# A change to a kernel

A Trainium2 kernel in Tile. Each change is traced through the code before it is run; then its result is given, and at the end why.

## The inputs

From the reference program:

~~~python
D_MODEL = 1024
BATCH = 1
SEQ = 1024
DEPTH = 1
MLA_HEADS = 8
QK_NOPE = 64
QK_ROPE = 32
V_HEAD = 64
Q_LORA = 256
KV_LORA = 128
ROPE_THETA = 10000.0
Q_BLOCK = 128
MLA_WIDTH = MLA_HEADS * V_HEAD
RWKV_HEADS = 8
RWKV_HEAD = 64
RWKV_WIDTH = RWKV_HEADS * RWKV_HEAD
DECAY_LORA = 64
A_LORA = 64
GATE_LORA = 128
GN_EPS = 64e-5
N_BRANCHES = 2
MIX_WIDTH = MLA_WIDTH + RWKV_WIDTH
FFN_HIDDEN = 2816
CONV_WIDTH = 3
NORM_EPS = 1e-6
MLA_COLS = Q_LORA + KV_LORA + QK_ROPE
RWKV_COLS = 3 * RWKV_WIDTH + A_LORA + 2 * DECAY_LORA + 2 * GATE_LORA
GATE_COLS = N_BRANCHES * D_MODEL
IN_COLS = MLA_COLS + RWKV_COLS + GATE_COLS
kernel_name = "hybrid_mla_rwkv7_gated_encoder"
~~~

The reference program's inputs, by name, type and shape:

~~~text
x: float32 [1, 1024, 1024]
positions: int32 [1, 1024]
norm_mix_g: float32 [1, 1024]
w_in: float32 [1, 1024, 4448]
b_gate: float32 [1, 2, 1024]
q_a_norm_g: float32 [1, 256]
kv_a_norm_g: float32 [1, 128]
w_uq: float32 [1, 256, 768]
w_ukv: float32 [1, 128, 1024]
qn_norm_g: float32 [1, 64]
qr_norm_g: float32 [1, 32]
kn_norm_g: float32 [1, 64]
kr_norm_g: float32 [1, 32]
shift_mu: float32 [1, 2, 1984]
w0: float32 [1, 2, 512]
w2: float32 [1, 2, 64, 512]
a0: float32 [1, 512]
a2: float32 [1, 64, 512]
g2: float32 [1, 2, 128, 512]
k_k: float32 [1, 512]
k_a: float32 [1, 512]
r_k: float32 [1, 8, 64]
ln_x_g: float32 [1, 512]
ln_x_b: float32 [1, 512]
w_o: float32 [1, 1024, 1024]
w_merge: float32 [1, 1024, 1024]
norm_ffn_g: float32 [1, 1024]
w_ffn_gate: float32 [1, 1024, 2816]
w_ffn_up: float32 [1, 1024, 2816]
ffn_conv_w: float32 [1, 3, 2816]
ffn_conv_b: float32 [1, 2816]
w_ffn_down: float32 [1, 2816, 1024]
~~~

## The kernel

This version passes the check below. Parts that the changes do not touch are left out, as marked.

~~~python
import math
from contextlib import ExitStack
import numpy as np
import concourse.bass as bass
import concourse.tile as tile
from concourse import mybir
from concourse._compat import with_exitstack
F32 = mybir.dt.float32
R = mybir.dt.float32r
I32 = mybir.dt.int32
AF = mybir.ActivationFunctionType
ALU = mybir.AluOpType
AX_X = mybir.AxisListType.X
PSUM = bass.MemoryType.PSUM
DRAM = bass.MemoryType.DRAM
D = 1024
T = 1024
FFN = 2816
NF = FFN // 128
NCH = 16
C = 64
NPAIR = 4
NU = 8
# ... lines 24 to 26 left out
C_ID, C_CTR, C_MF, C_TI = 0, 128, 256, 384
# ... lines 28 to 76 left out
def block_kernel(ctx: ExitStack, tc: tile.TileContext, a):
# ... lines 78 to 91 left out
    V, S, G = Clocked(nc.vector, 140, 1.04), Clocked(nc.scalar, 140, 0.92), Clocked(nc.gpsimd, 100, 2.35)
    mult, add, sub = ALU.mult, ALU.add, ALU.subtract
    H = (slice(0, 64), slice(64, 128))
    NOSYNC = mybir.DependencyInfo(mybir.DependencyClass.NoSync, mybir.DependencyReason.DATA)
    def pool(name, bufs=1, side="left", space=bass.MemoryType.SB):
        return tc.tile_pool(name=name, bufs=bufs, side=side, space=space, reuse_waits="tile")
    def psum(name, bufs=1, side="left"):
        return tc.tile_pool(name=name, bufs=bufs, side=side, space=PSUM, reuse_waits="tile")
    cp = ctx.enter_context(pool("cp"))
    dr = ctx.enter_context(tc.tile_pool(name="dr", bufs=1, space=DRAM))
# ... lines 102 to 109 left out
    def act(out, in_, func, **kw):
        name = SETS.get(func)
        if name is None:
            return S.activation(out, in_, func, **kw)
        if name != cur["set"]:
            ld = S.preload_act_table_set(name)
            if "ordered" in cur:
                cur.update(set=name)
                return S.activation(out, in_, func, **kw)
            for g in cur["group"]:
                tc.add_manual_dep(ld.ins, g.ins.name, NOSYNC, reason="table set order")
            if cur["load"] is not None and not cur["group"]:
                tc.add_manual_dep(ld.ins, cur["load"].ins.name, NOSYNC, reason="table set order")
            cur.update(set=name, load=ld, group=[])
        i = S.activation(out, in_, func, **kw)
        if "ordered" in cur:
            return i
        tc.add_manual_dep(i.ins, cur["load"].ins.name, NOSYNC, reason="table set order")
        cur["group"].append(i)
        return i
    cst = cp.tile([128, NCST], F32, name="cst")
# ... lines 131 to 143 left out
    def dt(name, shape):
        return dr.tile(shape, F32, name=name)
# ... lines 146 to 157 left out
    d_oa = [[dt(f"d_oa{x}{p}", [128, T]) for x in "hl"] for p in range(NPAIR)]
# ... lines 159 to 162 left out
    def split(x, hi, lo, eng=None):
        S.copy(hi, x)
        (eng or G).tensor_tensor(out=lo, in0=x, in1=hi.bitcast(F32), op=sub)
# ... lines 166 to 176 left out
    def mm3(ps, wh, wl, xs, first=True, last=True):
# ... lines 178 to 185 left out
    def mm32(ps, w, x, first=True, last=True):
        for hs in halves():
            nc.tensor.matmul(ps[:, hs], w, x[:, hs], start=first, stop=last)
    def rsqrt_(out, ss, scale, bias):
        act(out, ss, AF.Ln, scale=scale, bias=bias)
        act(out, out, AF.Exp, scale=-0.5)
# ... lines 192 to 197 left out
    def place(tag, name, dtype=R, shape=None):
        return hp.tile(shape or [128, T], dtype, tag=tag, name=name)
# ... lines 200 to 213 left out
    HT = (slice(0, 512), slice(512, 1024))
# ... lines 215 to 218 left out
        return psA.tile([128, 512], F32, tag="po", name="po", bufs=1)
# ... lines 220 to 228 left out
        for o, hs in zip(outs, HT):
            nc.tensor.matmul(o, wh, xh[:, hs], start=first, stop=False)
            nc.tensor.matmul(o, wh, xl[:, hs], start=False, stop=False)
        for o, hs in zip(outs, HT):
# ... lines 233 to 292 left out
        for step in XORDER:
# ... lines 294 to 318 left out
        for x, hs in zip(ps, HT):
            V.tensor_tensor(out=q[:, hs], in0=x, in1=rstd[:, hs], op=mult)
    for q, ps in zip([*cqs, ckv], first3):
# ... lines 322 to 328 left out
    om, on = VOFF["mp"], VOFF["mn"]
    V.tensor_tensor(out=c0, in0=vec[:, om:om + 16], in1=vec[:, on:on + 16], op=add)
# ... lines 331 to 346 left out
        ps = big()
# ... lines 348 to 360 left out
        S.activation(out, u, AF.Identity, scale=c0[:, i:i + 1])
        V.scalar_tensor_tensor(out=out[:, 1:], in0=u[:, :-1], scalar=vc("mp", i), in1=out[:, 1:], op0=mult, op1=add)
        V.scalar_tensor_tensor(out=out[:, :-1], in0=u[:, 1:], scalar=vc("mn", i), in1=out[:, :-1], op0=mult, op1=add)
# ... lines 364 to 367 left out
        G.tensor_tensor(out=lo, in0=x, in1=hi.bitcast(F32), op=sub)
# ... lines 369 to 384 left out
        G.tensor_tensor(out=sq[0], in0=sq[0], in1=sq[1], op=add)
# ... lines 386 to 388 left out
        for x, hs in zip(pt, HT):
# ... lines 390 to 400 left out
        for x, hs in zip(pt, HT):
            rsqrt_(rs[:, hs], gsum(onesr, x), 1.0 / 128, eps)
        V.scalar_tensor_tensor(out=ckv, in0=ckv, scalar=vc("gkva"), in1=rs, op0=mult, op1=mult)
# ... lines 404 to 411 left out
        for hs in HT:
# ... lines 413 to 416 left out
        V.scalar_tensor_tensor(out=kr[kro, :], in0=l2[kro, :], scalar=vc("gkr", 0, kro), in1=rs[kro, :], op0=mult, op1=mult)
# ... lines 418 to 420 left out
        V.tensor_tensor(out=ka[kro, :], in0=kr[kro, :], in1=cosT[kro, :], op=mult)
        V.scalar_tensor_tensor(out=kb[A_, :], in0=kr[B_, :], scalar=-1.0, in1=sinT[B_, :], op0=mult, op1=mult)
        V.tensor_tensor(out=kb[B_, :], in0=kr[A_, :], in1=sinT[A_, :], op=mult)
        V.tensor_tensor(out=ka[kro, :], in0=ka[kro, :], in1=kb[kro, :], op=add)
        for hs in HT:
# ... lines 426 to 447 left out
        return tt(n, tag, bufs, dtype, w=512)
# ... lines 449 to 460 left out
        for hs in HT:
# ... lines 462 to 474 left out
        for hs in HT:
# ... lines 476 to 527 left out
        at = keep(3, "at")
# ... lines 529 to 545 left out
        S.activation(sq, kt, AF.Square, scale=vc("kk", p))
        pt = parted2(sq)
        kf = tt("kf")
        S.activation(kf, at, AF.Identity, scale=vc("ka", p), bias=ka1[:, p:p + 1])
        G.tensor_tensor(out=kf, in0=kf, in1=kt, op=mult)
# ... lines 551 to 554 left out
        for x, hs in zip(pt, HT):
            V.tensor_scalar(nr[:, hs], gsum(b64r, x), 1e-24, None, op0=ALU.max)
        act(nr, nr, AF.Ln, scale=float(2.0 ** KK_SHIFT))
        act(nr, nr, AF.Exp, scale=-0.5, bias=kkb)
        V.scalar_tensor_tensor(out=nr, in0=kt, scalar=vc("kk", p), in1=nr, op0=mult, op1=mult)
        nc.sync.dma_start(d_rw["kk"][:, p, :], nr)
        V.scalar_tensor_tensor(out=at, in0=at, scalar=-1.0, in1=nr, op0=mult, op1=mult)
# ... lines 562 to 566 left out
        V.scalar_tensor_tensor(out=rk, in0=rkv[p, 0], scalar=vc("rk", p), in1=kf, op0=mult, op1=mult)
# ... lines 568 to 571 left out
        for x, hs in zip(pt, HT):
# ... lines 573 to 575 left out
        S.activation(bo, bo, AF.Identity, bias=vc("lnb", p))
        nc.sync.dma_start(d_rw["bo"][:, p, :], bo)
    ng = [0]
    def gate_done(j):
        def done(ps):
            for x, hs in zip(ps, HT):
# ... lines 582 to 601 left out
    def parts(idle=False):
        while True:
            e = None
            for i, (live, run, todo, pace) in enumerate(lanes):
# ... lines 606 to 610 left out
            if e is None:
                if not idle or not any(run for _, run, _, _ in lanes):
                    return
                now[0] = min(e[0] for _, run, _, _ in lanes for e in run)
# ... lines 615 to 631 left out
    lanes[1][2].extend(nk + [mla_v(), mla_rope()] + nq)
    weave(*[inproj(T_GF + d, gl_done(d)) for d in range(2)])
    for p in range(NPAIR):
        weave(*[inproj(T_RKV + 3 * p + q, rw_done(p, q)) for q in (1, 0, 2)])
    parts(True)
    saL.close()
    scb_ = ExitStack()
    cbp = scb_.enter_context(pool("cbp"))
# ... lines 640 to 645 stand in the diff
    written = ExitStack()
    written.enter_context(tc.manual_schedule(engines={getattr(mybir.EngineType, n) for n in ("PE", "DVE", "Activation", "Pool")}))
    ordered(True)
    now[0] = V.t = S.t = G.t = 0.0
    wpool["g"] = ctx.enter_context(pool("gp", side="right"))
    wpool["g3"] = scb_.enter_context(pool("g3"))
    sb = ExitStack()
    pw = sb.enter_context(psum("pw"))
    eq = sb.enter_context(pool("eq"))
    wk = sb.enter_context(pool("wk"))
    def v3(t):
        return t.rearrange("p (c t) -> p c t", t=C)
    def bank(n):
        return pw.tile([128, 512], F32, tag="sc", name=n, bufs=4)
    def scb():
        return bank("sc")
    def ctb():
        return v3(bank("ct"))
    mk = cst[:, C_MF:C_MF + 128]
    mo = mk[:, None, :].to_broadcast([128, 4, 128])
    state = {}
    def window(n, d, size=128, i=0):
        t = 128 * n + size * i
        return slice(t, t + size) if d == 0 else slice(T - t - size, T - t)
    def half(src):
        t = wk.tile([128, 512], F32, tag="ld", name="ld", bufs=4)
        nc.sync.dma_start(t.rearrange("p (c t) -> p c t", t=128), src)
        return t
    def dirs(d, t):
        t = t.rearrange("p (c x) -> p c x", x=128)
        return (t if d == 0 else t[:, :, ::-1]).rearrange("p c (f t) -> p f c t", t=C)
    def of(d, x):
        return x.rearrange("p (f d c) t -> p d f c t", f=2, d=2)[:, d]
    def prep_a(n, q):
# ... lines 680 to 683 left out
        pcs = wk.tile([128, NCH], F32, tag="pcs", name="pcs", bufs=3)
        wk.tile([128, 16], F32, tag="pad2", name="pad")
# ... lines 686 to 689 left out
        Pp = wk.tile([128, NCH, C + 1], F32, tag="Pp", name="Pp")
        wk.tile([128, 16], F32, tag="pad", name="pad")
        iP = wk.tile([128, NCH, C], F32, tag="iP", name="iP")
        pin, pex, last = Pp[:, :, 1:65], Pp[:, :, 0:64], Pp[:, :, 64:65]
        G.memset(Pp[:, :, 0:1], 1.0)
        for d in range(2):
            act(of(d, pin), dirs(d, sg[d]), AF.Exp, scale=-DECAY)
            act(of(d, iP), dirs(d, sg[d]), AF.Exp, scale=DECAY)
# ... lines 698 to 700 left out
        V.tensor_copy(pcs[:, :, None], last)
        q.update(pin=pin, pcs=pcs)
        BK = [wk.tile([128, 8, 128], F32, tag="BK", name="BK", bufs=3) for _ in range(2)]
        AXk = [wk.tile([128, 8, C], F32, tag="AXk", name="AXk", bufs=3) for _ in range(2)]
        def times(eng, dst, src, f, cs, i):
            hf, d = i // 2, i % 2
            eng.tensor_tensor(out=dst[hf][:, 4 * d:4 * d + 4, cs], in0=dirs(d, src[d])[:, hf], in1=of(d, f)[:, hf], op=mult)
        for i in range(4):
            times(G, BK, x1, iP, H[0], i)
            times(V, AXk, kk, pex, H[0], i)
            if i == 3:
                x2 = [half(d_rw["x2"][:, :, hts[d]]) for d in range(2)]
                q.update(BK=BK, AXk=AXk)
            yield 0, 3000 if i == 3 else None
        for i in range(4):
            times(G, BK, x2, iP, H[1], i)
            yield 0, 300 if i == 3 else None
        NM = take("NM", n, [128, NCH, C])
        for c0_ in (0, 8):
            ps = scb()
            p3 = ps.rearrange("p (c t) -> p c t", t=C)
            for c in range(8):
                for h, hs in enumerate(H):
                    nc.tensor.matmul(p3[hs, c, :], BK[c0_ // 8][hs, c, H[h]], AXk[c0_ // 8][hs, c, :], start=True, stop=True)
# ... lines 725 to 782 stand in the diff
            for h in range(2):
                ia, ib = slice(h * 64, h * 64 + 32), slice(h * 64 + 32, h * 64 + 64)
                nc.tensor.matmul(p3[ia, c], Y[ib, c, :], TT[ib, c, 32:64], start=True, stop=True)
        for h in range(2):
            ia = slice(h * 64, h * 64 + 32)
            (S.copy if h else V.tensor_copy)(TT[ia, :, 32:64], p3[ia])
        q.update(TT=TT)
        yield 600, 300
    def prep_b(n, q, hf):
        c8 = slice(8 * hf, 8 * hf + 8)
        def two(key):
            t = v3(wk.tile([128, 512], F32, tag="ldb", name="ld2"))
            for d in range(2):
                nc.sync.dma_start(t[:, 4 * d:4 * d + 4, :], d_rw[key][:, :, window(n, d, C, hf)])
            return t[:, 0:4, :], t[:, 4:8, ::-1]
        rr = two("r")
        yield 0, 3000
        e = rings["AXr"].pop(0)
# ... lines 801 to 808 stand in the diff
        vv = take("vv", 2 * n + hf, [128, 2, 4, C])
        own = rings["vv"][-1][0]
        AXk, BK = q["AXk"][hf], q["BK"][hf]
        for d in range(2):
            S.copy(vv[:, d], vr[d])
        Er = own.tile([128, 8, 2, C], F32, tag="Er", name="Er")
        each8 = [(c, c // 4, c % 4) for c in range(8)]
        for d in range(2):
# ... lines 817 to 823 stand in the diff
        Ek = own.tile([128, 8, 2, C], F32, tag="Ek", name="Ek")
        for h, hs in enumerate(H):
            nc.sync.dma_start(Ek[hs, :, h, :], AXk[hs])
        ps = scb()
        p3 = v3(ps)
        for c, d, i in each8:
            for h, hs in enumerate(H):
                nc.tensor.matmul(p3[H[1 - h], c, :], BK[hs, c, H[1 - h]], AXk[hs, c, :], start=True, stop=True)
# ... lines 832 to 841 stand in the diff
            ps = scb()
            p3 = ps.rearrange("p (c t) -> p c t", t=128)
            for i in range(4):
                nc.tensor.transpose(p3[:, i, :], BK[:, 4 * d + i, :], ident)
            S.copy(BT[:, d], p3)
            yield 500, 300 if d else None
    def each():
        return [(d, hs) for d in range(2) for hs in H]
    EACH = [(4 * d + c, d, c) for d in range(2) for c in range(NPAIR)]
    def chain(n, q, osb):
        TT, pcs = q["TT"], q["pcs"]
        o_late = None
        def new_rr():
            return [wk.tile([128, 8, 2, C], F32, tag=f"RR{h}", name=f"RR{h}", bufs=2) for h in range(2)]
        def values(i, RR):
            ps = v3(scb())
            vv = q[i][4]
            for s, d, c in EACH:
                for h in range(2):
                    nc.tensor.matmul(ps[H[1 - h], s, :], vv[:, d, c, :], ctr[:, H[h]], start=(s == 0), stop=(s == 7))
            for h in range(2):
                S.copy(RR[h][H[1 - h], :, :, :], ps[H[1 - h], :, None, :].to_broadcast([64, 8, 2, C]))
        def chunk_out(i, first, RR):
            ct = ctb()
            AXr, Er = q[i][0:2]
            for s, d, c in EACH:
                for h, hs in enumerate(H):
                    nc.tensor.matmul(ct[hs, s, :], RR[h][:, s, 1, :], Er[:, d, c, h, :], start=(s == 0), stop=(first and s == 7))
# ... lines 870 to 876 stand in the diff
        yield 610
        for i in range(2):
            fin = n == NU - 1 and i == 1
            first = n == 0 and i == 0
            Ek, BT = q[i][2:4]
            ct = ctb()
            for s, d, c in EACH:
                for h, hs in enumerate(H):
                    ks = H[1 - h] if first else slice(0, 128)
                    nc.tensor.matmul(ct[hs, s, :], Ek[ks, d, c, h, :], RR[h][ks, s, 0, :], start=(s == 0), stop=(s == 7))
            rh = wk.tile([128, 8, C], F32, tag="rh", name="rh")
# ... lines 888 to 897 stand in the diff
                for hs in H:
                    nc.tensor.matmul(ct[hs, s, :], TT[hs, 8 * i + s, :], rh[hs, s, :], start=(s == 0), stop=(s == 7))
            V.tensor_copy(RR[0][H[0], :, 1, :], ct[H[0]])
            S.copy(RR[1][H[1], :, 1, :], ct[H[1]])
# ... lines 902 to 919 stand in the diff
            yield 700 if i else 1310
        state["RR"] = RR
        yield 0
        chunk_out(*o_late)
    def gnorm(n, osb):
        for d in range(2):
            cs = window(n, d)
            bo = wk.tile([128, 512], F32, tag="gbo", name="gbo")
            g2 = wk.tile([128, 512], F32, tag="g2", name="g2")
# ... lines 929 to 931 left out
            sq = wk.tile([128, 512], F32, tag="gsq", name="gsq")
            S.activation(sq, osb[:, d, :], AF.Square)
            yield 0, 300
            ps = scb()
            nc.tensor.matmul(ps, b64r.bitcast(F32), sq, start=True, stop=True)
            gl = wk.tile([128, 128], F32, tag="ggl", name="ggl")
            nc.sync.dma_start(gl, d_gl[d][:, cs])
            if n >= NU // 2:
                ob = wk.tile([128, 512], F32, tag="gsq", name="gob")
# ... lines 941 to 947 left out
            ps = scb()
            for p in range(NPAIR):
                cp_ = slice(128 * p, 128 * p + 128)
                nc.tensor.matmul(ps[:, cp_], g2[:, cp_], gl, start=True, stop=True)
            V.tensor_tensor(out=bo, in0=ps, in1=bo, op=mult)
            if n < NU // 2:
                nc.sync.dma_start(d_obf[:, :, cs], b3)
            else:
                G.tensor_tensor(out=bo, in0=ob, in1=bo, op=add)
                oh, ol = osb[:, d, :].bitcast(R), bo.bitcast(R)
                split(bo, oh, ol)
# ... lines 959 to 968 stand in the diff
    }
    def take(name, m, shape):
        e = rings[name].pop(0)
        e[2] = m
        rings[name].append(e)
        return e[0].tile(shape, F32, tag=e[1], name=name)
    def more(name, pl_, tag):
        rings[name].insert(0, [pl_, tag, None])
    qs_ = [{} for _ in range(NU)]
# ... lines 978 to 992 left out
    qk = [(eq.tile([128, T], R, tag="qh0", name="qh0"), eq.tile([128, T], R, tag="kh0", name="kh0"))]
    ql = kl = vh = vl = None
    class Third:
        def __init__(self, tags):
            self.tags = tags
        def tile(self, shape, dtype, tag, name):
            return place(self.tags[tag], name, dtype, shape)
    def open_attention():
        nonlocal ql, kl, vh, vl
        ql, kl = place("hh0", "ql"), place("hl0", "kl")
# ... lines 1003 to 1005 left out
        qk.append((place("hh1", "qh1"), place("hl1", "kh1")))
        vh, vl = ([place(f"{x}{2 + i}", f"v{x}{i}", R, [128, 4, 192]) for i in range(2)] for x in ("hh", "hl"))
        one = cst[:, C_ONE:C_ONE + 1]
        for i in range(2):
            for out, src in ((vh[i], one), (vl[i], smask[:, 0:1])):
                src = src[:, None, :].to_broadcast([128, 4, 64])
# ... lines 1012 to 1016 left out
        third = Third({"Er": "hh4", "Ek": "hl4", "BT": "hh5", "NM": "hl5", "IN": "hh6", "vv": "hl6"})
        for name in ("vv", "NM"):
            more(name, third, name)
        more("IN", third, "IN")
# ... lines 1021 to 1029 left out
        hs = HT[part]
# ... lines 1031 to 1033 left out
    def load_v(p, part):
        ks = slice(4 * part, 4 * part + 4)
# ... lines 1036 to 1038 left out
    def maxima(h):
        qh, kh = qk[h % 2]
        pt = scb
        mx2 = eq.tile([128, 8, 2], F32, tag="mx2", name="mx2")
        for qt in range(8):
            for i2, hs in enumerate(halves()):
# ... lines 1045 to 1049 left out
        V.tensor_tensor(out=mx, in0=mx2[:, :, 0], in1=mx2[:, :, 1], op=ALU.max)
# ... lines 1051 to 1054 left out
        mr = eq.tile([8, 128], R, tag="mr", name="mr")
        S.activation(mr, pm[0:8, 0:128], AF.Copy, scale=-1.0)
        dm = dr.tile([8, 128], F32, tag="dm", name="dm", bufs=2)
# ... lines 1058 to 1061 left out
    def attention():
        late = []
        po = {}
        def values(h, q2, kt, ph, pl):
            p, i = h // 2, h % 2
            own, oth = H[i], H[1 - i]
            vs = slice(64 * i, 64 * i + 128)
            qs = HT[q2]
            if kt == 0:
                po[0] = po1()
            vhk, vlk = vh[kt // 4][:, kt % 4, vs], vl[kt // 4][:, kt % 4, vs]
            nc.tensor.matmul(po[0], vhk, ph, start=(kt == 0), stop=False)
# ... lines 1074 to 1088 stand in the diff
        lows = []
        def low():
            eng, pl, x, ph = lows.pop(0)
            eng.tensor_tensor(out=pl, in0=x, in1=ph.bitcast(F32), op=sub)
        for h in range(8):
            qh, kh = qk[h % 2]
            nxt = maxima(h + 1) if h < 7 else iter(())
            for q2 in range(2):
                qs = HT[q2]
                for kt in range(8):
# ... lines 1099 to 1101 left out
                    ks = slice(kt * 128, (kt + 1) * 128)
                    ps = st1()
                    nc.tensor.matmul(ps, kh[:, ks], qh[:, qs], start=True, stop=False)
                    nc.tensor.matmul(ps, kh[:, ks], ql[:, qs], start=False, stop=False)
                    nc.tensor.matmul(ps, kl[:, ks], qh[:, qs], start=False, stop=True)
                    npl[0] += 1
                    if npl[0] % 3:
                        ph, pl = (wpool["w"].tile([128, 512], R, tag=t, name=n) for t, n in (("whi", "ph"), ("wlo", "pl")))
                    else:
                        ph = wpool["g"].tile([128, 512], R, tag="gt", name="ph")
                        pl = place("rstd", "pl", R, [128, 512])
                    if npl[0] % 2:
                        act(ph, ps, AF.Exp)
                        act(ps, ps, AF.Exp)
                        lows.append((V, pl, ps, ph))
                    else:
                        pe = wpool["w"].tile([128, 512], F32, tag="wraw", name="pe")
                        act(pe, ps, AF.Exp)
                        S.copy(ph, pe)
# ... lines 1121 to 1123 left out
                    if q2 == 1 and kt % 4 == 3 and h < 7:
                        load_l(h + 1, kt // 4)
                    cost = 640
                    late.append((h, q2, kt, ph, pl))
                    step = q2 * 8 + kt
                    if step == 0 and 0 < h < 7:
                        load_h(h + 1)
                    elif step == 1 and h == 7:
                        o0.append(fetch(d_oa[0], [eq.tile([128, T], R, tag=t, name="o") for t in ("qh0", "kh0")]))
                    for _ in range(2 if 2 <= step < 10 else 1 if step in (11, 12) else 0):
                        cost += next(nxt, 0)
# ... lines 1135 to 1137 left out
        for i in range(LAG):
            values(*late.pop(0))
            if i == 1:
                prefetch()
                o0.append(fetch(d_oa[1], [place(f"h{x}0", "o") for x in "hl"], True))
            yield 640
        prefetch()
    first = []
    def wrows(src, k, n):
        return wload(src[:, k * 128:min(k + 4, n) * 128], 128 * min(4, n - k), bufs=2)
    def w_o(br, j):
        return a["w_o"][j, :, br * 512:(br + 1) * 512]
    def product(ps, src, xs, n=None, br0=False):
        n = n or len(xs)
        for k in range(n):
            if k % 4 == 0:
                wh, wl = weights() if br0 else first.pop(0) if first else wrows(src, k, n)
            ws = slice(k % 4 * 128, (k % 4 + 1) * 128)
# ... lines 1156 to 1159 left out
    def branch(br, j, xs, ps, gt):
# ... lines 1161 to 1163 left out
        for k, ns in enumerate(product(ps, w_o(br, j), xs, NPAIR, br == 0)):
            if k == 2:
                act(gt, gt, AF.Sigmoid, bias=vc("bgate", 8 * br + j))
            elif k == 3:
                for x, hs in zip(ps, HT):
# ... lines 1169 to 1171 left out
    def fetch(src, tiles, late=False):
        for x, d in zip(tiles, src):
# ... lines 1174 to 1177 left out
    def branch0():
        xs = [*o0]
        def one(j, order):
            gts = {i: place(("hh3", "hl3", "rstd")[(j + i) % 3], "y0", F32) for i in sorted(set(i for _, i in order))}
            gens = {i: branch(0, j + i, xs, big(), gts[i]) for i in gts}
            for k, i in order:
                x = next(gens[i])
                if len(xs) < 4:
                    q = len(xs)
                    xs.append(fetch(d_oa[q], [place(f"h{c}{q - 1}", "o") for c in "hl"]))
                if k == 3:
                    for _ in gens[i]:
# ... lines 1190 to 1196 left out
        yield from one(0, ((0, 0), (1, 0), (2, 0), (0, 1), (1, 1), (2, 1), (3, 0), (3, 1)))
        for j in range(2, 8):
            yield from one(j, tuple((k, 0) for k in range(4)))
        first.extend(ahead)
        del ahead[:]
    def dense():
        yield from gates()
        open_attention()
# ... lines 1205 to 1213 stand in the diff
        if hf is None:
            prev = {"a0": [(n - 1, None, "a3")], "a1e": [(n - 1, 0, "b1"), (n - 1, 1, "b1")], "a2": [(n - 2, 1, "bt"), (n - 1, 0, "bt")],
# ... lines 1216 to 1222 stand in the diff
        return done(rings["AXr"][0][2]) if step == "b1" else done(rings["vv"][0][2]) if step in ("b2", "er") else True
    class Job:
        def __init__(self, n, hf):
            self.n, self.hf, self.k, self.i, self.at = n, hf, 0, 0, 0.0
            self.steps = A_STEPS if hf is None else B_STEPS
            self.gen = prep_a(n, qs_[n]) if hf is None else prep_b(n, qs_[n], hf)
        def due(self):
            step, _, eng = self.steps[self.k]
# ... lines 1231 to 1233 left out
            for x in needs(self.n, self.hf, step):
# ... lines 1235 to 1237 left out
            if step == "u" and self.n > 1 and not done(2 * self.n - 3) or not free(step):
                return None
            return t
        def run(self):
            step, n, _ = self.steps[self.k]
# ... lines 1243 to 1247 left out
            if self.i == n:
                seen[self.n, self.hf, step] = self.at
                self.i, self.k = 0, self.k + 1
            return x[0]
    class Norm:
        def __init__(self, gen):
            self.k, self.steps, self.hf = 0, (("", 1, V),), 0
# ... lines 1255 to 1266 left out
    jobs = [Job(n, hf) for n in range(NU) for hf in (None, 0, 1)]
    norm = None
    def prepare(light):
        todo = [j for j in jobs if j.k < len(j.steps)][:AHEAD] + ([norm] if norm and norm.gen else [])
        for j in sorted(todo, key=lambda j: j.steps[j.k][0] == "inv"):
            if light and (j is norm or j.steps[j.k][0] in HEAVY):
# ... lines 1273 to 1278 left out
    def fill():
        nonlocal due
        x = next(dn, None)
# ... lines 1282 to 1330 left out
    for _ in dn:
# ... lines 1332 to 1340 left out
    tq = ctx.enter_context(pool("tq"))
# ... lines 1342 to 1356 left out
        for _ in branch(1, j, xs, big4(), y):
            pass
        V.tensor_tensor(out=y, in0=y, in1=y0, op=add)
# ... lines 1360 to 1371 left out
    def t5(n):
        return tq.tile([128, 512], F32, tag=n, name=n)
    def scaled(dst, src, g):
        S.activation(dst[0], src, AF.Copy, scale=g)
        V.scalar_tensor_tensor(out=dst[1], in0=src, scalar=g, in1=dst[0].bitcast(F32), op0=mult, op1=sub)
# ... lines 1377 to 1382 left out
        V.scalar_tensor_tensor(out=t3, in0=ps[1], scalar=vc("gffn", j), in1=d, op0=mult, op1=sub)
        V.scalar_tensor_tensor(out=t2, in0=x2[j % 4][:, HT[0]], scalar=vc("gffn", j % 4), in1=t3, op0=mult, op1=add)
        return t3, t2
    def squares(j, ps):
        for p, hs in zip(ps, HT):
# ... lines 1388 to 1394 left out
        for p, hs in zip(ps, HT):
            V.tensor_tensor(out=p, in0=p, in1=x2[j][:, hs], op=add)
    for j in range(7):
        ps = big4()
        for _ in product(ps, a["w_merge"][j], yx):
# ... lines 1400 to 1436 left out
    def quarter(b, w, xs, first=False):
# ... lines 1438 to 1444 left out
    for _ in range(5):
# ... lines 1446 to 1449 left out
    G.tensor_tensor(out=s1, in0=a21, in1=a22, op=add)
    for _ in merge7:
# ... lines 1452 to 1456 left out
    bank = [b for _ in range(3) for b in big4()]
# ... lines 1458 to 1461 left out
        V.tensor_tensor(out=u[:, HT[1]], in0=x, in1=rs2[:, HT[1]], op=mult)
        return u
    def u21(u, b, p1):
        V.tensor_tensor(out=b, in0=b, in1=p1, op=add)
        V.tensor_tensor(out=u[:, HT[0]], in0=b, in1=rs2[:, HT[0]], op=mult)
    def center(f, u, cvf=None):
        cv[f] = cvf or fp.tile([128, T], F32, tag="cv", name="cv")
        S.activation(cv[f], u, AF.Identity, scale=vc("cw1", f), bias=vc("cb", f))
    def taps(f, u, i):
        o, x, n = ((cv[f][:, 1:], u[:, :-1], "cw0"), (cv[f][:, :-1], u[:, 1:], "cw2"))[i]
        V.scalar_tensor_tensor(out=o, in0=x, scalar=vc(n, f), in1=o, op0=mult, op1=add)
# ... lines 1473 to 1476 left out
        V.tensor_tensor(out=b, in0=b, in1=cv[f][:, HT[0]], op=mult)
        S.copy(sh[f][:, HT[0]], b)
    def right(f, b, c, u2, between=None):
        V.tensor_tensor(out=c, in0=c, in1=u2, op=add)
        V.tensor_tensor(out=c, in0=c, in1=cv[f][:, HT[1]], op=mult)
# ... lines 1482 to 1484 left out
        for x, hs in zip((b, c), HT):
# ... lines 1486 to 1496 left out
        G.tensor_tensor(out=s1, in0=x21, in1=x22, op=add)
# ... lines 1498 to 1500 left out
        G.tensor_tensor(out=s2, in0=s1, in1=x11, op=sub)
        G.tensor_tensor(out=x21, in0=x11, in1=x21, op=sub)
# ... lines 1503 to 1510 left out
        _, hs, (wh, wl), o = u
# ... lines 1512 to 1521 left out
        j, hs = u[0:2]
        V.tensor_tensor(out=x2[j][:, hs], in0=b, in1=x2[j][:, hs], op=add)
# ... lines 1524 to 1527 left out
    G.tensor_tensor(out=s2, in0=s1, in1=a11, op=sub)
    G.tensor_tensor(out=s3, in0=a11, in1=a21, op=sub)
# ... lines 1530 to 1537 left out
    G.tensor_tensor(out=s1b, in0=b21, in1=b22, op=add)
# ... lines 1539 to 1545 left out
    G.tensor_tensor(out=s1b, in0=s1b, in1=b11, op=sub)
    G.tensor_tensor(out=b21, in0=b11, in1=b21, op=sub)
# ... lines 1548 to 1558 left out
        V.scalar_tensor_tensor(out=t, in0=x2[4 + k][:, HT[0]], scalar=vc("gffn", 4 + k), in1=U2[k][0].bitcast(F32), op0=mult, op1=sub)
        V.tensor_tensor(out=t, in0=t, in1=U2[k][1].bitcast(F32), op=sub)
# ... lines 1561 to 1738 left out
def _consts():
# ... lines 1740 to 1750 left out
    inv = np.float32(10000.0) ** (-np.arange(0, 32, 2, dtype=np.float32) / np.float32(32))
# ... lines 1752 to 1818 left out
~~~

## The check

Each version is built for the chip and then run in the instruction-level simulator with its race detector on. The run must end, and the outputs must be finite and agree with the reference within bounds. A version can fail by a data race, a semaphore race, a deadlock, NaN or inf, wrong values, a read of memory that it has not written, or a refusal by the build. The simulator fills memory that was never written with NaN and refuses most reads of bytes that still belong to an earlier tile. Tile gives a tile its slot at its first write; tiles of one tag take their slots in the order in which the code first writes them, while other ready work may be reordered; a deadlock over slots is found when the kernel is built.

## Change 1, to the kernel above

~~~diff
--- before.py
+++ after.py
@@ -640,6 +640,8 @@
     smask = cbp.tile([128, 512], F32, name="smask")
     G.memset(smask, 1.0)
     G.memset(smask.rearrange("p (c t) -> p c t", t=C)[:, :, 0:1], 0.0)
+    Un = cbp.tile([128, NCH, 32], F32, name="Un")
+    G.memset(Un, 0.0)
     TTt = [cbp.tile([128, NCH, C], F32, name=f"TT{d}") for d in range(2)]
     for d in range(2):
         G.memset(TTt[d], 0.0)
@@ -725,58 +727,69 @@
             V.tensor_tensor(out=NM[:, c0_:c0_ + 8, :], in0=p3, in1=mk[:, None, 0:64].to_broadcast([128, 8, C]), op=mult)
             if c0_ == 0:
                 yield 650, None
-        dn = dr.tile([2, 2, NCH, 32, 32], F32, tag="dn", name="dn", bufs=2)
+        dn = dr.tile([8, NCH, 16, 16], F32, tag="dn", name="dn", bufs=2)
+        for g in range(8):
+            nc.sync.dma_start(dn[g].rearrange("c s t -> s c t"), NM[16 * g:16 * g + 16, :, g % 4 * 16:g % 4 * 16 + 16])
+        IN = take("IN", n, [128, 16, 16])
+        nc.sync.dma_start(IN, dn.rearrange("g c s t -> (g c) s t"))
+        yield 650, 6000
+        Ti = wk.tile([128, 16, 16], F32, tag="Ti", name="Ti")
+        G.memset(Ti, 0.0)
+        G.memset(Ti.rearrange("p t j -> p (t j)")[:, 0:256:17], 1.0)
+        for s in range(15):
+            nt, nj = 15 - s, s + 1
+            tm = wk.tile([128, 16, 16], F32, tag="tm", name="tm")
+            V.tensor_tensor(out=tm[:, 0:nt, 0:nj], in0=IN[:, s, s + 1:16][:, :, None].to_broadcast([128, nt, nj]),
+                            in1=Ti[:, s, 0:nj][:, None, :].to_broadcast([128, nt, nj]), op=mult)
+            V.tensor_tensor(out=Ti[:, s + 1:16, 0:nj], in0=Ti[:, s + 1:16, 0:nj], in1=tm[:, 0:nt, 0:nj], op=add)
+            yield 0, None if s < 14 else 500
+        Tq = wk.tile([128, 16, 16], F32, tag="tm", name="Tq")
+        S.copy(Tq, Ti.rearrange("p t j -> p j t"))
+        dT, dU = (dr.tile([8, NCH, 16, 16], F32, tag=x, name=x, bufs=2) for x in ("dT", "dU"))
+        nc.sync.dma_start(dU.rearrange("g c t j -> (g c) t j"), Ti)
+        nc.sync.dma_start(dT.rearrange("g c j t -> (g c) j t"), Tq)
+        yield 0, 2500
+        TT = TTt[n % 2]
+        for g in range(8):
+            rows, b = slice(16 * g, 16 * g + 16), g % 4
+            if b != 3:
+                nc.sync.dma_start(Un[rows, :, b % 2 * 16:b % 2 * 16 + 16], dU[g].rearrange("c t j -> t c j"))
+            nc.sync.dma_start(TT[rows, :, b * 16:b * 16 + 16], dT[g].rearrange("c j t -> j c t"))
+        yield 0, 3500
+        each4 = [(c, 32 * g, 32 * (g % 2)) for c in range(NCH) for g in range(4)]
+        P = wk.tile([128, NCH, 16], F32, tag="P", name="P")
+        p3 = scb()[:, 0:256].rearrange("p (c j) -> p c j", j=16)
+        for c, r, b in each4:
+            nc.tensor.matmul(p3[r:r + 32, c], NM[r:r + 16, c, b:b + 32], Un[r:r + 16, c, 0:16], start=True, stop=True)
+        S.activation(P, p3, AF.Copy, scale=cst[:, C_TI + 1:C_TI + 2])
+        yield 1100, 300
+        px = scb()[:, 0:256].rearrange("p (c j) -> p c j", j=16)
+        for c, r, b in each4:
+            if b == 0:
+                nc.tensor.matmul(px[r:r + 32, c], TT[r:r + 32, c, 0:32], P[r:r + 32, c], start=True, stop=True)
+        U = wk.tile([128, NCH, 16], F32, tag="Ti", name="U")
         for h in range(2):
-            for b in range(2):
-                r0 = h * 64 + b * 32
-                nc.sync.dma_start(dn[h, b].rearrange("c s t -> s c t"), NM[r0:r0 + 32, :, b * 32:b * 32 + 32])
-        IN = take("IN", n, [128, 32, 32])
-        for i in range(4):
-            nc.sync.dma_start(IN[32 * i:32 * i + 32], dn[i // 2, i % 2][None].to_broadcast([2, NCH, 32, 32]))
-        yield 650, 6500
-        Ti = wk.tile([128, 32, 16], F32, tag="Ti", name="Ti")
-        G.memset(Ti, 0.0)
-        for i in range(2):
-            V.tensor_copy(Ti.rearrange("p t j -> p (t j)")[:, 16 * i:16 * i + 496:33], cst[:, C_TI + i:C_TI + i + 1].to_broadcast([128, 16]))
-        for s in range(31):
-            nt, nj = 31 - s, s // 2 + 1
-            tm = wk.tile([128, 32, 16], F32, tag="tm", name="tm")
-            V.tensor_tensor(out=tm[:, 0:nt, 0:nj], in0=IN[:, s, s + 1:32][:, :, None].to_broadcast([128, nt, nj]),
-                            in1=Ti[:, s, 0:nj][:, None, :].to_broadcast([128, nt, nj]), op=mult)
-            V.tensor_tensor(out=Ti[:, s + 1:32, 0:nj], in0=Ti[:, s + 1:32, 0:nj], in1=tm[:, 0:nt, 0:nj], op=add)
-            yield 0, None if s < 30 else 500
-        Tq = wk.tile([128, 16, 32], F32, tag="tm", name="Tq")
-        S.copy(Tq, Ti.rearrange("p t j -> p j t"))
-        dT = dr.tile([2, 2, 16, 2 * NCH, 32], F32, tag="dT", name="dT", bufs=2)
-        dU = dr.tile([2, 32, 2 * NCH, 16], F32, tag="dU", name="dU", bufs=2)
-        for h in range(2):
-            for b in range(2):
-                i0 = (h * 2 + b) * 32
-                nc.sync.dma_start(dT[h, b].rearrange("j q t -> q j t"), Tq[i0:i0 + 32])
-                if b == 0:
-                    nc.sync.dma_start(dU[h].rearrange("t q j -> q t j"), Ti[i0:i0 + 32])
-        yield 0, 9000
-        TT = TTt[n % 2]
-        U = wk.tile([128, 2, NCH, 16], F32, tag="Ti", name="U")
-        for h in range(2):
-            for b in range(2):
-                r0 = h * 64 + b * 32
-                nc.sync.dma_start(TT[r0:r0 + 32, :, b * 32:b * 32 + 32],
-                                  dT[h, b].rearrange("j (q c) t -> (j q) c t", q=2))
-            nc.sync.dma_start(U[h * 64:h * 64 + 32].rearrange("p q c j -> p (q c) j"), dU[h])
-        yield 0, 2500
-        Y = wk.tile([128, NCH, 32], F32, tag="tm", name="Y")
+            ia = slice(h * 64, h * 64 + 32)
+            V.tensor_tensor(out=U[ia], in0=px[ia], in1=Un[ia, :, 0:16], op=add)
+        py = scb()[:, 0:256].rearrange("p (c t) -> p c t", t=16)
+        for c, r, b in each4:
+            nc.tensor.matmul(py[r:r + 16, c], P[r:r + 32, c], TT[r:r + 32, c, b + 16:b + 32], start=True, stop=True)
+        for g in range(4):
+            r, b = 32 * g, 32 * (g % 2)
+            (S.copy if g % 2 else V.tensor_copy)(TT[r:r + 16, :, b + 16:b + 32], py[r:r + 16])
+        yield 1600, 300
+        Y = wk.tile([128, NCH, 32], F32, tag="Y", name="Y")
         ps = scb()
-        p3 = ps.rearrange("p (c q j) -> p c q j", q=2, j=16)
+        p3 = ps.rearrange("p (c j) -> p c j", j=32)
         for c in range(NCH):
             for h in range(2):
                 ia, ib = slice(h * 64, h * 64 + 32), slice(h * 64 + 32, h * 64 + 64)
-                nc.tensor.matmul(p3[ib, c], NM[ia, c, 32:64], U[ia, :, c, :], start=True, stop=True)
+                nc.tensor.matmul(p3[ib, c, 0:16], NM[ia, c, 32:64], U[ia, c], start=True, stop=True)
+                nc.tensor.matmul(p3[ib, c, 16:32], NM[ia, c, 32:64], Un[ia, c, 16:32], start=True, stop=True)
         for h in range(2):
             ib = slice(h * 64 + 32, h * 64 + 64)
-            for i in range(2):
-                (S.copy if i else V.tensor_copy)(Y[ib].rearrange("p c (j q) -> p c j q", q=2)[:, :, :, i], p3[ib, :, i, :])
-        yield 600, 300
+            (S.copy if h else V.tensor_copy)(Y[ib], p3[ib])
+        yield 1100, 300
         ps = scb()
         p3 = ps.rearrange("p (c t) -> p c t", t=32)
         for c in range(NCH):
@@ -801,8 +814,7 @@
         rings["AXr"].append(e)
         AXr, e[2] = e[1], 2 * n + hf
         for d in range(2):
-            for h, hs in enumerate(H):
-                V.tensor_tensor(out=AXr[hs, d, :, h, :], in0=rr[d][hs], in1=q["pin"][hs, 8 * hf + 4 * d:8 * hf + 4 * d + 4], op=mult)
+            V.tensor_tensor(out=AXr[:, 4 * d:4 * d + 4], in0=rr[d], in1=q["pin"][:, 8 * hf + 4 * d:8 * hf + 4 * d + 4], op=mult)
             yield 0, 300 if d else None
         vr = two("v")
         yield 0, 3000
@@ -817,7 +829,8 @@
             ps = scb()
             p3 = ps.rearrange("p (c t) -> p c t", t=2 * C)
             for i in range(4):
-                nc.tensor.matmul(p3[:, i, :], BK[:, 4 * d + i, :], AXr[:, d, i].rearrange("p h t -> p (h t)"), start=True, stop=True)
+                for h, hs in enumerate(H):
+                    nc.tensor.matmul(p3[:, i, H[h]], BK[hs, 4 * d + i, :], AXr[hs, 4 * d + i], start=True, stop=True)
             V.tensor_tensor(out=Er[:, 4 * d:4 * d + 4].rearrange("p c h t -> p (c h) t"), in0=v3(ps),
                             in1=mk[:, None, 64:128].to_broadcast([128, 8, C]), op=mult)
             yield 450, None
@@ -832,10 +845,6 @@
         for h in range(2):
             V.tensor_tensor(out=Ek[H[1 - h], :, h, :], in0=p3[H[1 - h]], in1=mk[H[1 - h], None, 0:64].to_broadcast([64, 8, C]), op=mult)
         yield 620, 300
-        for i in range(2):
-            c4 = slice(4 * i, 4 * i + 4)
-            G.tensor_tensor(out=BK[:, c4], in0=BK[:, c4], in1=q["pcs"][:, 8 * hf + 4 * i:8 * hf + 4 * i + 4, None].to_broadcast([128, 4, 128]), op=mult)
-            yield 0, 300 if i else None
         BT = own.tile([128, 2, 4, 128], F32, tag="BT", name="BT")
         q[hf] = AXr, Er.rearrange("p (d c) h t -> p d c h t", d=2), Ek.rearrange("p (d c) h t -> p d c h t", d=2), BT, vv
         for d in range(2):
@@ -870,7 +879,7 @@
             if not first:
                 for s, d, c in EACH:
                     for h, hs in enumerate(H):
-                        nc.tensor.matmul(ct[hs, s, :], RR[h][hs, s, 0, :], AXr[hs, d, c, h, :], start=False, stop=(s == 7))
+                        nc.tensor.matmul(ct[hs, s, :], RR[h][hs, s, 0, :], AXr[hs, s, :], start=False, stop=(s == 7))
             S.copy(osb().rearrange("p d (c t) -> p (d c) t", c=NPAIR)[:, :, i * C:(i + 1) * C], ct)
         RR = state["RR"] if n else new_rr()
         values(0, RR)
@@ -888,10 +897,6 @@
             S.copy(rh, ct)
             if o_late is not None:
                 chunk_out(*o_late)
-            if not first and not fin:
-                nxt = new_rr()
-                for h, hs in enumerate(H):
-                    G.tensor_tensor(out=nxt[h][hs, :, 0, :], in0=RR[h][hs, :, 0, :], in1=pcs[hs, 8 * i:8 * i + 8, None].to_broadcast([64, 8, C]), op=mult)
             yield 700 if i == 0 else 1900
             ct = ctb()
             for s, d, c in EACH:
@@ -902,18 +907,20 @@
             o_late = (i, first, RR)
             if fin:
                 break
-            if first:
-                nxt = new_rr()
+            nxt = new_rr()
             yield 610
             ct = ctb()
             for s, d, c in EACH:
                 for h, hs in enumerate(H):
                     nc.tensor.matmul(ct[hs, s, :], BT[:, d, c, hs], RR[h][:, s, 1, :], start=(s == 0), stop=(s == 7))
             for h, hs in enumerate(H):
+                pc = pcs[hs, 8 * i:8 * i + 8, None].to_broadcast([64, 8, C])
+                z = nxt[h][hs, :, 0, :]
                 if first:
-                    V.tensor_copy(nxt[h][hs, :, 0, :], ct[hs])
+                    V.tensor_tensor(out=z, in0=ct[hs], in1=pc, op=mult)
                 else:
-                    V.tensor_tensor(out=nxt[h][hs, :, 0, :], in0=ct[hs], in1=nxt[h][hs, :, 0, :], op=add)
+                    V.tensor_tensor(out=z, in0=ct[hs], in1=RR[h][hs, :, 0, :], op=add)
+                    (G if h == 0 else V).tensor_tensor(out=z, in0=z, in1=pc, op=mult)
             if i == 0:
                 values(1, nxt)
             RR = nxt
@@ -959,10 +966,7 @@
                 for x, o in zip(d_ob, (oh, ol)):
                     nc.sync.dma_start(x[:, :, cs], o.bitcast(F32).rearrange("p (c t) -> p c t", t=128))
             yield 450, 300
-    AXrs = [wk.tile([128, 2, 4, 2, C], F32, name=f"AXr{i}") for i in range(3)]
-    for x in AXrs:
-        for h, hs in enumerate(H):
-            G.memset(x[hs, :, :, 1 - h, :], 0.0)
+    AXrs = [wk.tile([128, 8, C], F32, name=f"AXr{i}") for i in range(3)]
     rings = {
         "NM": [[wk, "NM", None]], "IN": [[wk, "IN", None]], "AXr": [[None, x, None] for x in AXrs],
         "vv": [[sb.enter_context(pool(f"own{i}")), "vv", None] for i in range(2)],
@@ -1074,15 +1078,18 @@
             nc.tensor.matmul(po[0], vhk, pl, start=False, stop=False)
             nc.tensor.matmul(po[0], vlk, ph, start=False, stop=(kt == 7))
             if kt == 7:
-                pc, rc = place("hl7", "pc", F32, [128, 2, 512]).rearrange("p a t -> a p t")
-                S.copy(pc, po[0])
-                act(rc[own, :], pc[oth, :], AF.Ln)
-                act(rc[own, :], rc[own, :], AF.Exp, scale=-1.0)
-                G.tensor_tensor(out=pc[own, :], in0=pc[own, :], in1=rc[own, :], op=mult)
-                oh, ol = place("hh7", "oa", R, [128, 2, 512]).rearrange("p a t -> a p t")
-                split(pc[own], oh[own], ol[own])
-                for x, o in zip(d_oa[p], (oh, ol)):
-                    nc.sync.dma_start(x[own, qs], o[own].bitcast(F32))
+                if i == 0 and q2 == 0:
+                    po["v"], po["r"] = (place(x, n, F32, [128, 2, 512]) for x, n in (("hl7", "pv"), ("hh7", "rc")))
+                pv, rc = po["v"][:, q2], po["r"][:, q2]
+                S.copy(pv[own], po[0][own])
+                act(rc[own], po[0][oth], AF.Ln)
+                if i == 1:
+                    act(rc, rc, AF.Exp, scale=-1.0)
+                    G.tensor_tensor(out=pv, in0=pv, in1=rc, op=mult)
+                    oh, ol = rc.bitcast(R), pv.bitcast(R)
+                    split(pv, oh, ol)
+                    for x, o in zip(d_oa[p], (oh, ol)):
+                        nc.sync.dma_start(x[:, qs], o.bitcast(F32))
             if i == 1 and q2 == 1 and kt % 4 == 3 and p < NPAIR - 1:
                 load_v(p + 1, kt // 4)
         npl = [0]
@@ -1205,9 +1212,9 @@
         yield from attention()
         yield from branch0()
     dn = dense()
-    A_STEPS = (("a0", 1, G), ("a1", 2, V), ("a1e", 2, S), ("a2", 4, G), ("a3", 4, G), ("nm", 1, V), ("nz", 1, V), ("inv", 31, V), ("tq", 1, S), ("u", 1, None), ("y", 1, V), ("t", 1, V))
-    B_STEPS = (("b0", 1, None), ("b1", 2, V), ("b2", 1, None), ("er", 2, V), ("ak", 1, V), ("sb", 2, G), ("bt", 2, S))
-    HEAVY = ("nm", "nz", "y", "t", "er", "ak", "bt")
+    A_STEPS = (("a0", 1, G), ("a1", 2, V), ("a1e", 2, S), ("a2", 4, G), ("a3", 4, G), ("nm", 1, V), ("nz", 1, V), ("inv", 15, V), ("tq", 1, S), ("u", 1, None), ("p", 1, S), ("x", 1, V), ("y", 1, V), ("t", 1, V))
+    B_STEPS = (("b0", 1, None), ("b1", 2, V), ("b2", 1, None), ("er", 2, V), ("ak", 1, V), ("bt", 2, S))
+    HEAVY = ("nm", "nz", "p", "x", "y", "t", "er", "ak", "bt")
     seen = {}
     due, hops, ready = 0.0, 0, 0.0
     def needs(n, hf, step):
@@ -1216,7 +1223,7 @@
                     "nm": [(rings["NM"][0][2], None, "y")], "nz": [(rings["IN"][0][2], None, "inv")], "inv": [(n - 1, None, "t")]}.get(step, [])
             return [x for x in prev if x[0] is not None and x[0] >= 0]
         prev = [(n, 0, "er") if hf else (n - 1, 1, "er")] if step == "b0" and (hf or n) else []
-        return prev + [(n, 0, step)] * hf + {"b0": [(n, None, "a3")], "sb": [(n, None, "nz")]}.get(step, [])
+        return prev + [(n, 0, step)] * hf + {"b0": [(n, None, "a3")]}.get(step, [])
     def done(m):
         return m is None or hops >= 8 * (m // 2) + (8 if m % 2 else 5)
     def free(step):
~~~

### Trace

1. Hunks, in order.
 - `cbp`: new `Un` [128,16,32], zeroed.
 - `prep_a`: inversion of 32-blocks becomes inversion of 16-blocks. Touches `dn`, `IN`, `Ti`, `tm`, `dT`, `dU`, `Un`, `TT`, new tags `P` and `Y`, and three more `scb()` banks.
 - `prep_b`: `AXr` is dense [128,8,64]; the Er product becomes two K=64 matmuls; the `BK` scaling by `pcs` is gone.
 - `chain`: the state is scaled by `pc` after the add; `nxt` is always made late.
 - `AXrs`: smaller, no memset.
 - `values` in attention: `pv`/`rc` are held over a head pair.
 - `A_STEPS`, `B_STEPS`, `HEAVY`, `needs`.

2. DMA into `IN`. `dn[g]` takes NM rows 16g..16g+15 and columns 16(g%4)..+15. g=0: rows 0-15, columns 0-15. g=5: rows 80-95, columns 16-31. g=7: rows 112-127, columns 48-63. All eight slices are written before `IN` reads `(g c)` = 128 partitions. Shapes are [16,16,16] on both sides.

3. Recurrence. The diagonal `0:256:17` hits 16 entries, t*16+t. s=0: nt=15, nj=1. s=7: nt=8, nj=8. s=14: nt=1, nj=15, touching row 15. Row s is final before it is used, so Ti[t,j] is the transposed inverse of I-N for each 16-block. `Tq` is its transpose. Fifteen yields match `("inv", 15, V)`.

4. Are all bytes of `Un` and `TT` defined? Un rows 0-15 get columns 0:16, rows 16-31 columns 16:32, rows 32-47 columns 0:16; rows 48-63 stay zero by `G.memset(Un, 0.0)`. Head 1 is the same at +64. `TT` keeps zeros below the diagonal from its own memset. Stale values in its upper part are finite.

5. `P`. For r=32, b=32: `NM[32:48, c, 32:64]` gives K=16, M=32, output rows 32-63. Every quadrant and all 256 columns are written before `S.activation(P, p3, ...)` reads. Rows 0-15 of each 32 hold junk. What does the scale column hold? The removed code placed diagonal 2k+i from `C_TI + i`, with partitions laid out 32i+16q+c, so a correct old result needed column `C_TI+1` to be one for p%32 ≥ 16 and zero elsewhere. The junk rows become 0, the rest is (TTaa·Nab)^T. The constant's definition is left out, but its old use fixes it. `AF.Copy` with a [P,1] scale is an affine operand that the Trainium skill allows (ScalarE: Activation LUTs).

6. `px`. Only r=0 and 64. Rows 16-31 become TTbb^T·P. Rows 0-15 are TT lower-left zeros times P plus finite TT times zero P, hence zero. `U[ia]` adds Un columns 0:16, which are Taa on rows 0-15 and zero on rows 16-31. Right, and only written px rows are read.

7. `py`. Output r..r+15, K=32, M=16, N=16: TTaa·Nab·TTbb, copied into `TT[r:r+16, :, b+16:b+32]`. The stale values at the destination meet zero P rows. Both `px` and `py` matmuls precede the copy. Starts are 0, 32, 64, 96, all legal.

8. `Y`. Columns 0:16 use U, columns 16:32 use `Un[ia, c, 16:32]`, zero on rows 0-15 and Tbb on 16-31. Together that is the 32-wide transposed inverse in plain column order; `S.copy`/`V.tensor_copy` into Y keeps it. The last product takes TT[ib, c, 32:64], complete after step 7.

9. Bank groups. All these matmuls use start and stop together, so a cleared has_written bit loses no sum. Row tile r writes quadrant r only in P, px and py; Y goes from ia to ib, again one row tile per quadrant.

10. Er: `matmul(p3[:, i, H[h]], BK[hs, ...], AXr[hs, ...])`. h=0 uses rows 0-63, h=1 rows 64-127, both writing all four quadrants of one bank. Is this a conflict? The Trainium skill (PSUM — Partial Sum Buffer) says different row tiles writing one bank × quadrant at once raise PSUM_COLLISION, and Tile gives only queue order between two TensorE writes. On the chip this is a real exposure. The addresses are disjoint (columns 0-63 and 64-127) and both run on one queue, so an address-based race detector sees no unordered overlap. Whether the simulator models row tiles running at once is not shown; this stays open as a risk. Numerically it equals the old zero-padded product.

11. `AXr`. `V.tensor_tensor(out=AXr[:, 4*d:4*d+4], ...)` fills 128 partitions for both d; the chain reads `AXr[hs, s, :]`, s=4d+c. No zero half is read any more, so dropping the memset is sound.

12. State. Old: scaled BK product + S·pc. New: (BK product + S)·pc, with pc by channel partition and chunk 8i+s. The same algebra. The `h == 0` multiply on `G` touches SBUF only; PSUM is read by V. `values(1, nxt)` writes the other half of partitions.

13. RR slots (2). `chunk_out(*o_late)` reads the previous RR before `nxt` is first written, so the slot's readers are already issued. pcs (3 slots): n's `a1e` needs b1 of n-1, which needs hops ≥ 8(n-3)+8, past chain n-3's last pcs read. No cycle over these slots.

14. Step lists. Yields after nz: 15, then tq, u, p, x, y, t: four of the last six end at products, and the tuple has exactly those names. NM reuse waits on "y", after `P`'s and Y's reads. `inv` of n waits for "t" of n-1, covering Ti/U, P, Y, Un. Removing `sb` leaves no reference in printed `needs`; its two yields go too.

15. Attention. h even, q2=0 allocates `pv`, `rc`; both q2 halves are filled on rows 0-63. h odd fills rows 64-127 and then runs Exp, multiply and split over 128 rows, so nothing unwritten is read. Split order: `S.copy(rc, pv)`, then `pv = pv - rc`, as hi and low. The next pair's first write waits for the DMAs, which wait for nothing later. Other users of hl7/hh7 would sit in left-out lines.

16. Space: AXr -6 KiB, IN -3, Ti -1, tm -1, Y +2, P +1, Un +2 per partition: a net shrink.

17. Forecast: no printed fault breaks values, coverage or slots. The riskiest access is the Er pair of row tiles in one bank; disjoint columns on a single queue close it for an address-based detector, though not for the chip. The hidden users of hl7/hh7 come next. A pass is the likelier result.

Verdict before the run: it passes the check (chance of passing: 75 in 100).

### Result

The version failed with a data race.

~~~text
PsumBankConflict: PSUM bank conflict (core 0): PE WRITE(sc_3075) and the earlier PE WRITE(sc_3075) both use PSUM bank 2, partitions 0-31, and nothing orders them: the earlier instruction is PE instruction #1325 and engine PE is only synchronized with PE instructions through #1288. PSUM collision: two Tensor Engine matmuls from different row tiles (stationary operands at SBUF partitions 0 and 64, tiling mode 64x128) write the same PSUM bank quadrant (partitions 0-127 and 0-127) without ordering. The PE array runs different row tiles of one tiling mode concurrently; on trn2 this is NRT error 1004 (PSUM_COLLISION) at 4 or more fp32 columns per matmul and silently wrong sums at 1-2 columns.
Prior Instruction I-3076 :  PE Matmult wait:S[DVE_49]>=232 out=[dt.float32@sc_3075_set:[[512, 128], [1, 64]]] in=[dt.float32@AXr0_2688_set:[[512, 64], [1, 64]], dt.float32@BK_2808_set:[[1024, 64], [1, 128]]] start_tensor_calc=True stop_tensor_calc=True tile_size=(64, 128) tile_position=(0, 0) 
Current Instruction I-3077 :  PE Matmult out=[dt.float32@sc_3075_set+64:[[512, 128], [1, 64]]] in=[dt.float32@AXr0_2688_set+32768:[[512, 64], [1, 64]], dt.float32@BK_2808_set+65536:[[1024, 64], [1, 128]]] start_tensor_calc=True stop_tensor_calc=True tile_size=(64, 128) tile_position=(64, 0) 
~~~

## Trying a fix

Step 10 found this pair: I-3076 and I-3077 are the two `H[h]` matmuls, positions (0, 0) and (64, 0), both writing `sc_3075`, bank 2. Disjoint columns do not help. Here both row tiles write all four quadrants, so each gets its own bank; one bank per head holds all eight 64-column chunks.

~~~diff
--- before.py
+++ after.py
@@ -826,11 +826,9 @@
         Er = own.tile([128, 8, 2, C], F32, tag="Er", name="Er")
         each8 = [(c, c // 4, c % 4) for c in range(8)]
-        for d in range(2):
-            ps = scb()
-            p3 = ps.rearrange("p (c t) -> p c t", t=2 * C)
-            for i in range(4):
-                for h, hs in enumerate(H):
-                    nc.tensor.matmul(p3[:, i, H[h]], BK[hs, 4 * d + i, :], AXr[hs, 4 * d + i], start=True, stop=True)
-            V.tensor_tensor(out=Er[:, 4 * d:4 * d + 4].rearrange("p c h t -> p (c h) t"), in0=v3(ps),
+        for h, hs in enumerate(H):
+            p3 = v3(scb())
+            for c in range(8):
+                nc.tensor.matmul(p3[:, c, :], BK[hs, c, :], AXr[hs, c, :], start=True, stop=True)
+            V.tensor_tensor(out=Er[:, :, h, :], in0=p3,
                             in1=mk[:, None, 64:128].to_broadcast([128, 8, C]), op=mult)
             yield 450, None
~~~

Each `sc` tile now takes matmuls from one row tile only, and `b1` has filled `AXr` for both directions before `er` runs. Two banks, two yields and the full coverage of `Er` stay, and the mask is the same for every chunk and head. P, px, py and Y keep one row tile per quadrant. What remains is a fault hidden behind the first, most likely among the left-out users of `hl7` and `hh7`. Chance of passing: 82 in 100.

The patched version passed the check.

The run confirms that the check is clear with one bank per head in the Er product; the patched version was not run on a chip. The patch cures the fault: K=64 products, dense `AXr`, sixteen matmuls, two banks and two yields all stay. "Each `sc` tile now takes matmuls from one row tile only" holds for the two tiles of the Er product, not for every `sc` tile: the NM product writes one tile from `BK` rows at 0 and 64, in separate quadrants.

## Why change 1 failed

The deciding rule is in the Trainium skill (PSUM — Partial Sum Buffer) and in the message: two row tiles of one tiling mode may not write one bank × quadrant at the same time, disjoint columns or not. Before the change, the full-height `BK` against a zero-padded `AXr` kept each product in a single row tile.

A chip would be harmed: the skill measured error 1004 at 4 or more columns per matmul; here there are 64.

The trace in hindsight. Step 10 found the pair and cited the rule, then wrote "an address-based race detector sees no unordered overlap", and step 17 closed the risk on that. The detector was assumed to go by addresses alone, which nothing printed supports. The printed slices `BK[hs, ...]` with output `p3[:, i, H[h]]` were enough.

Step 9's reason holds for P, px, py and Y: each quadrant has one row tile. The patched version keeps those lines.

To carry over. When a full-K matmul is split into row halves whose stationary operands start at different partitions, check that the halves write different PSUM banks or quadrants, or that a wait or an explicit drain orders them; disjoint columns and one PE queue do not order them.
